# A change to a kernel

A Trainium2 kernel in raw Bass. Each change is traced through the code before it is run; then its result is given, and at the end why.

## The inputs

From the reference program:

~~~python
D_MODEL = 1024
BATCH = 1
SEQ = 512
DEPTH = 2
DEC_BATCH = 1
DEC_SEQ = 32
PAST_LEN = 1024
CHUNK = 64
KEY_BLOCK = 16
N_AB = (DEPTH + 1) // 2
N_C = DEPTH // 2
D_A = D_MODEL
P_A = 64
H_A = D_A // P_A
N_A = 128
G_A = 2
CONV_K = 4
CONV_DIM_A = D_A + 2 * G_A * N_A
H_B = 4
DK_B = D_MODEL // 2 // H_B
DV_B = D_MODEL // H_B
GLA_LOWRANK = 16
GLA_GATE_NORM = 16.0
HGRN_EXPAND = 128
H_C = D_MODEL // HGRN_EXPAND
DK_C = HGRN_EXPAND
DV_C = D_MODEL // H_C
D_C = H_C * DK_C
D_FF = 2816
EPS = 1e-6
TINY = 1e-30
IN_AB = D_A + CONV_DIM_A + H_A + 2 * H_B * DK_B + 2 * H_B * DV_B + GLA_LOWRANK
IN_C = 2 * D_C + 2 * H_C * DV_C
F32 = jnp.float32
kernel_name = 'hybrid_ssd_gla_hgrn2_macaron_stream'
~~~

The reference program's inputs, by name, type and shape:

~~~text
x_prompt: float32 [1, 512, 1024]
x_sample: float32 [1, 32, 1024]
state_ssm: float32 [1, 1, 16, 64, 128]
state_conv: float32 [1, 1, 3, 1536]
state_gla: float32 [1, 1, 4, 128, 256]
state_hgrn: float32 [1, 1, 8, 128, 128]
norm_ffn1: float32 [2, 1024]
ffn1_w_gu: float32 [2, 1024, 5632]
ffn1_w_down: float32 [2, 2816, 1024]
norm_mix: float32 [2, 1024]
ab_w_in: float32 [1, 1024, 5664]
ssm_conv_w: float32 [1, 4, 1536]
ssm_conv_b: float32 [1, 1536]
ssm_dt_bias: float32 [1, 16]
ssm_a_log: float32 [1, 16]
ssm_d: float32 [1, 16]
ssm_norm_w: float32 [1, 1024]
gla_w_gk: float32 [1, 16, 512]
gla_b_gk: float32 [1, 512]
gla_norm_w: float32 [1, 256]
ab_w_out: float32 [1, 2048, 1024]
c_w_in: float32 [1, 1024, 4096]
hgrn_lb_logits: float32 [1, 1024]
hgrn_norm_w: float32 [1, 128]
c_w_out: float32 [1, 1024, 1024]
norm_ffn2: float32 [2, 1024]
ffn2_w_gu: float32 [2, 1024, 5632]
ffn2_w_down: float32 [2, 2816, 1024]
norm_final: float32 [1024]
~~~

## The kernel

This version passes the check below. Parts that the changes do not touch are left out, as marked.

~~~python
from contextlib import ExitStack
import concourse.bass as bass
from concourse import mybir
F = mybir.dt.float32
FR = mybir.dt.float32r
I32 = mybir.dt.int32
ALU = mybir.AluOpType
ACT = mybir.ActivationFunctionType
ds = bass.ds
P = 128
D = 1024
KT = D // P
TP, TS = 512, 32
T = TP + TS
HT = T // 2
CH = 128
NC = TP // CH
TPAD = TP + CH
FF = 2816
FT = FF // P
GROUPS = [(0, 12), (12, 10)]
NXT = 12
HA, PA = 16, 64
# ... lines 24 to 26 left out
CREDIT = 4
TREE = [64, 32, 16, 8, 4, 2, 1]
LV = len(TREE) + 1
V_F1, V_MIX, V_F2, V_FIN, V_CW, V_CB, V_SN = 0, 16, 32, 48, 56, 104, 116
V_GN, V_HN, V_BG, V_LB = 128, 130, 131, 135
NV = 143
NORM_COL = [V_F1, V_MIX, V_F2, V_F1 + 8, V_MIX + 8, V_F2 + 8, V_FIN]
FIRST = 3
def dense_plan():
    phases, rows = [], []
# ... lines 37 to 39 left out
    def ffn(tag):
        for g, (_, nf) in enumerate(GROUPS):
            phase(f"{tag}_up{g}", 2 * nf, KT)
            phase(f"{tag}_down{g}", KT, nf)
# ... lines 44 to 57 left out
def build(nc, a, o):
    phases, unit_rows = dense_plan()
    plan = {name: (u, n, k) for name, u, n, k in phases}
    with ExitStack() as ctx:
        def sem(name):
            return ctx.enter_context(nc.semaphore(name))
        def at(name, shape, offset, dt=F):
            return nc.alloc_sbuf_tensor_at(name, [P] + list(shape), dt, offset=offset)
        def place(name, shape, where, dt=F):
            off, n = where[0], 4
            for s in shape:
                n *= s
            where[0] += (n + 63) // 64 * 64
            assert where[0] <= nc.sbuf_usable_end, (name, where[0], nc.sbuf_usable_end)
            return at(name, shape, off, dt)
        w = [(nc.sbuf_base + 63) // 64 * 64]
        H = place("H", [KT, T], w)
        XH = place("XH", [KT, T], w, FR)
        XL = place("XL", [KT, T], w, FR)
        raw_at = [w[0] + s * 12 * P * 4 for s in range(4)]
        raw = [place(f"raw{s}", [12, P], w) for s in range(4)]
        whi = [place(f"whi{s}", [12, P], w, FR) for s in range(2)]
        wlo = [place(f"wlo{s}", [12, P], w, FR) for s in range(2)]
        RS = place("RS", [T], w)
# ... lines 82 to 84 left out
        ACC = place("ACC", [T], w)
        assert 2 * T >= D
        ident = place("ident", [P], w)
        ones = place("ones", [P], w)
        vec = place("vec", [NV], w)
        cst = place("cst", [36], w)
        LB = place("LB", [4, KT], w)
        eps = place("eps", [1], w)
        TRI = place("TRI", [P], w)
        MASK = place("MASK", [5, P], w)
        free = w[0]
# ... lines 96 to 110 stand in the diff
        keep_ab = w[0]
        XC = place("XC", [NXT, T], w)
        YH = at("YH", [KT, T], keep_ab, FR)
        keep_sz = w[0]
# ... lines 115 to 125 left out
        XCC = place("XCC", [NXT, CH], w)
        DCC = place("DCC", [CH], w)
# ... lines 128 to 132 left out
        XD = place("XD", [D], w)
        HSIO = at("HSIO", [KT, P], w[0])
        XDE = place("XDE", [D], w)
        BT = place("BT", [2 * P], w)
        CBM = place("CBM", [2, CH], w)
        LM = place("LM", [4, 4, CH], w)
        EP = place("EP", [KT, CH], w)
# ... lines 140 to 146 left out
        SEL = [at(f"SEL{q}", [4, P], raw_at[q] + 8 * P * 4) for q in range(4)]
        SELP = place("SELP", [KT, P], w)
# ... lines 149 to 166 left out
        ON = place("ON", [KT, T], w)
# ... lines 168 to 177 left out
        PD = ctx.enter_context(nc.psum_tensor("PD", [P, 4, 512], F))
        PM = ctx.enter_context(nc.psum_tensor("PM", [P, 4, 512], F))
# ... lines 180 to 185 left out
        names = """hi_ready lo_ready unit_done pair_read consts_made rows_landed vec_psum vec_ready x_psum h_ready
            xh_ready xl_ready sq_ready acc_done ms_ready rs_ready gate_scaled silu_done act_made ah_ready al_ready
            lowrank_landed lb_in lb_exp small_landed masks_made conv_ready xc_ready z_scaled sz_ready
            dt_abs dt_exp dt_plus dt_log last_rows last_psum last_copied last_stored d_psum selectors
            chunk_copied chunk_turned chunk_dct end_psum end_diff end_exp x_scaled cb_psum cb_masked
            cum_psum cum_diff decay_exp decay_made spread_psum spread_exp y_psum y_gated y_squared y_mean y_rstd
            y_weighted yh_ready yl_ready state_psum state_new h0_psum h0_landed h0_ready hout_psum hout_copied
# ... lines 193 to 203 stand in the diff
            engines[e].wait_ge(s, value)
            if not isinstance(value, int):
                engines[e].sem_inc(passed[e], 1)
        def states_out(e):
            e.wait_ge(S["last_stored"], 32)
            e.wait_ge(S["hout_stored"], 64)
        def loop(e, lo, hi, body):
            if hi - lo >= 2:
                with engines[e].Fori(lo, hi) as i:
                    body(i)
            elif hi - lo == 1:
                body(lo)
# ... lines 216 to 232 stand in the diff
            def columns(name, view, start=0, end=None):
                u0, n, k = plan[name]
                def body(i):
                    for b in range(4):
                        s = (u0 + b) % 4
                        load(u0 + 4 * i + b, s, view(b, i), k).then_inc(raw_landed[s], 16)
                loop("sp", start, n // 4 if end is None else end, body)
            def ffn(tag, gu, down):
                gu = gu.rearrange("(k p) n -> p k n", p=P)
                for g, (f0, nf) in enumerate(GROUPS):
                    columns(f"{tag}_up{g}", lambda b, i: gu[:, :, ds(i * (2 * P) + ((b % 2) * FF + (f0 + b // 2) * P), P)])
                    dn = down[f0 * P:(f0 + nf) * P, :].rearrange("(k p) n -> p k n", p=P)
                    columns(f"{tag}_down{g}", lambda b, i: dn[:, :, ds(i * (4 * P) + b * P, P)])
# ... lines 246 to 254 left out
            load(u, u % 4, win[:, :, COL_DT:COL_DT + HA], KT, HA, 0).then_inc(raw_landed[u % 4], 16)
            load(u, u % 4, win[:, :, COL_LR:COL_LR + 16], KT, 16, 32).then_inc(S["lowrank_landed"], 16)
            columns("ab_xbc", plain(win, COL_XBC), 0, 1)
            sp.wait_ge(S["h_ready"], 2 * KT)
            sp.dma_start(WGK[32:48, :], a["gla_w_gk"][0]).then_inc(S["small_landed"], 16)
            sp.dma_start(DTW[0:HA, 7, 0:1], a["ssm_dt_bias"].rearrange("o h -> h o")).then_inc(S["small_landed"], 16)
            sp.dma_start(DTW[0:HA, 7, 1:2], a["ssm_a_log"].rearrange("o h -> h o")).then_inc(S["small_landed"], 16)
            sp.dma_start(D16[32:48, 0:1], a["ssm_d"].rearrange("o h -> h o")).then_inc(S["small_landed"], 16)
            ssm = "o b (m e) p n -> (e p) (o b m) n"
            for e in range(2):
                sp.dma_start(H0[e * PA:(e + 1) * PA, :, :], a["state_ssm"].rearrange(ssm, e=2)[e * PA:(e + 1) * PA]).then_inc(S["h0_landed"], 16)
# ... lines 266 to 268 left out
            sp.wait_ge(S["last_copied"], 1)
            sp.dma_start(o["conv_p"].rearrange("o b r (c p) -> (o b r c) p", p=P), CLST[0:36, :]).then_inc(S["last_stored"], 16)
            sp.dma_start(o["conv_s"].rearrange("o b r (c p) -> (o b r c) p", p=P), CLST[36:72, :]).then_inc(S["last_stored"], 16)
            columns("ab_outy", plain(wy, 0), 1)
            for k, (dst, src) in enumerate(((o["ssm_p"], HIO), (o["ssm_s"], HSIO))):
                sp.wait_ge(S["hout_copied"], k + 1)
                for e in range(2):
                    sp.dma_start(dst.rearrange(ssm, e=2)[e * PA:(e + 1) * PA], src[e * PA:(e + 1) * PA, :, :]).then_inc(S["hout_stored"], 16)
            u0 = plan["ab_heads"][0]
            def gla(h):
                for b, col in enumerate([ds(h * P + COL_Q, P), ds(h * P + COL_K, P),
                                         ds(h * (2 * P) + COL_V, P), ds(h * (2 * P) + (COL_V + P), P)]):
                    s = (u0 + b) % 4
                    load(u0 + 4 * h + b, s, win[:, :, col], KT).then_inc(raw_landed[s], 16)
            loop("sp", 0, 4, gla)
            columns("ab_g", plain(win, COL_G))
            columns("ab_outo", plain(wo, 0))
            ffn("l0f2", a["ffn2_w_gu"][0], a["ffn2_w_down"][0])
            ffn("l1f1", a["ffn1_w_gu"][1], a["ffn1_w_down"][1])
# ... lines 288 to 299 stand in the diff
        def _(pool):
            pool.sem_inc(S["lo_ready"], CREDIT)
            pool.memset(rows[:, :, :], 0.0).then_inc(S["consts_made"], 1)
# ... lines 303 to 308 stand in the diff
            pool.drain().then_inc(S["consts_made"], 1)
            pool.memset(TRI[:, :], 1.0)
            pool.memset(MASK[:, :, :], 0.0)
            pool.drain()
            pool.affine_select(out=TRI[:, :], in_=TRI[:, :], compare_op=ALU.is_ge, fill=0.0, base=0,
                               pattern=[[1, P]], channel_multiplier=-1)
            for n, hf in enumerate(TREE[2:]):
# ... lines 316 to 352 left out
            for name, u0, n, k in phases:
# ... lines 354 to 364 left out
                if name in ("ab_heads", "c_heads"):
                    lo(u0, 0, k)
                    lo(u0 + 1, 0, k)
                    if name == "ab_heads":
                        pool.wait_ge(S["unit_done"], u0 + CREDIT)
                        states_out(pool)
                        scan_consts(GM)
                    else:
                        pool.wait_ge(S["h_ready"], 5 * KT)
# ... lines 374 to 382 left out
        def _(act):
            A = act.activation
            def logs_set():
                act.preload_act_table_set("natural_log_exp_and_others")
            def hi(ps, i, k):
                hold("act", raw_landed[ps % 4], 16 * i + 16 * (ps // 4 + 1))
                if ps == plan["ab_small"][0]:
                    act.wait_ge(S["lowrank_landed"], 16)
                hold("act", S["unit_done"], 4 * i + (ps - 1 + CREDIT))
                A(whi[ps % 2][:, 0:k, :], raw[ps % 4][:, 0:k, :], ACT.Copy).then_inc(S["hi_ready"], 1)
            def run(name, evac):
                u0, n, k = plan[name]
                steps = max(n // 4, 1)
                def body(i):
                    for b in range(min(4, n)):
                        hi(u0 + b + 2, i, k)
                        evac(i, b)
                loop("act", 0, steps - 1, body)
                i = steps - 1
                for b in range(min(4, n)):
                    ahead = u0 + 4 * i + b + 2
                    if ahead < len(unit_rows):
                        hi(ahead, 0, unit_rows[ahead])
                    evac(i, b)
            def x_out(e, m, final=False):
# ... lines 408 to 418 stand in the diff
            hidden = [0]
            def ffn(tag, e, final=False):
                for g, (f0, nf) in enumerate(GROUPS):
                    base = hidden[0]
                    def up(i, b):
                        if b % 2 == 0:
                            hold("act", S["gate_scaled"], 2 * i + (base + b // 2 + 1))
                            A(TG[:, :], TG[:, :], ACT.Silu).then_inc(S["silu_done"], 1)
                        else:
                            hold("act", S["act_made"], 2 * i + (base + b // 2 + 1))
# ... lines 429 to 450 stand in the diff
                hold("act", S["conv_ready"], 4 * i + (b + 1))
                A(XC[:, ds(4 * i + b, 1), 0:TP].rearrange("p a t -> p (a t)"), CV[b % 2][:, 0:TP], ACT.Silu)
                A(XC[:, ds(4 * i + b, 1), TP:T].rearrange("p a t -> p (a t)"), CV[b % 2][:, TP + 3:T + 3], ACT.Silu)
                act.drain().then_inc(S["xc_ready"], 1)
            run("ab_xbc", xbc)
            def dt_exps():
                act.wait_ge(S["dt_abs"], 1)
                A(DTW[0:HA, 2, :], DTW[0:HA, 1, :], ACT.Exp, scale=-1.0)
                A(DTW[0:HA, 7, 2:3], DTW[0:HA, 7, 1:2], ACT.Exp)
                act.drain().then_inc(S["dt_exp"], 1)
            def dt_log():
                act.wait_ge(S["dt_plus"], 1)
                A(DTW[0:HA, 4, :], DTW[0:HA, 3, :], ACT.Ln).then_inc(S["dt_log"], 1)
            def small_copies():
                act.wait_ge(S["last_psum"], 1)
                A(CLST[:, :], PM[:, 2, 0:P], ACT.Copy).then_inc(S["last_copied"], 1)
# ... lines 467 to 668 left out
            def gate(i, b):
                hold("act", S["g_scaled"], 4 * i + (b + 1))
                A(GS[:, :], GG[:, :], ACT.Silu).then_inc(S["gs_ready"], 1)
                hold("act", S["go_made"], 4 * i + (b + 1))
                A(tile(GOH, 4 * i + b), GG[:, :], ACT.Copy).then_inc(S["goh_ready"], 1)
            run("ab_g", gate)
            run("ab_outo", lambda i, b: x_out(2, 4 * i + b))
            rms(2)
            ffn("l0f2", 3)
            ffn("l1f1", 4)
            heads("c_heads", 8, CM, 4, 1.0, 12)
# ... lines 680 to 690 stand in the diff
            def run(name, evac):
                u0, n, _ = plan[name]
                def body(i):
                    for b in range(min(2, n)):
                        hold("dve", S["unit_done"], 2 * i + (u0 + b + 1 + CREDIT))
                        evac(2 * i + b, u0 + b, b)
                loop("dve", 0, max(n // 2, 1), body)
            def x_out(e, m, final=False):
                if not final:
# ... lines 700 to 706 stand in the diff
                dve.memset(ACC[:, :], 0.0)
                dve.drain().then_inc(S["acc_done"], 1)
            def residual(e, scale, with_x, final=False):
                def evac(m, ps, b):
                    STT(two(tile(H, m)), pair(ps), scale, two(tile(H, m)), ALU.mult, ALU.add)
# ... lines 712 to 717 stand in the diff
            def ffn(tag, e, final=False):
                dve.wait_ge(S["rs_ready"], e)
                for g, (f0, nf) in enumerate(GROUPS):
                    base = hidden[0]
                    def up(u, ps, b):
                        if b == 0:
                            TT(two(TG[:, :]), pair(ps), two(RS[:, :]), ALU.mult).then_inc(S["gate_scaled"], 1)
                            dve.drain().then_inc(S["pair_read"], 1)
                            return
                        TT(two(TU[:, :]), pair(ps), two(RS[:, :]), ALU.mult)
                        dve.drain().then_inc(S["pair_read"], 1)
                    u0, n, _ = plan[f"{tag}_up{g}"]
                    def body(i):
                        for b in range(2):
                            hold("dve", S["unit_done"], 2 * i + (u0 + b + 1 + CREDIT))
                            up(None, u0 + b, b)
                        hold("dve", S["silu_done"], i + (base + 1))
                        TT(AV[:, :], TG[:, :], TU[:, :], ALU.mult).then_inc(S["act_made"], 1)
                        dve.drain()
                        hold("dve", S["ah_ready"], i + (base + 1))
                        TT(tile(AL, i), AV[:, :], tile(AH, i).bitcast(F), ALU.subtract).then_inc(S["al_ready"], 1)
                        dve.drain()
                    loop("dve", 0, nf, body)
# ... lines 741 to 749 stand in the diff
            dve.drain()
            TT(LB[:, 1, :], LB[:, 1, :], LB[:, 2, :], ALU.mult)
            dve.drain()
# ... lines 753 to 766 stand in the diff
            dve.memset(XE[1][:, 0:3], 0.0)
            dve.wait_ge(S["masks_made"], 1)
            dve.wait_ge(S["rs_ready"], 2)
            def small(m, ps, b):
                TT(two(DTG[0:64, :]), pair(ps)[0:64], two(RS[0:64, :]), ALU.mult)
                dve.drain().then_inc(S["pair_read"], 1)
            run("ab_small", small)
            def xbc(m, ps, b):
# ... lines 775 to 782 left out
                for k in range(1, 4):
                    dve.drain()
                    last = STT(cv[:, :], e[:, k:k + T + 3], vec[:, ds(m + (V_CW + NXT * k), 1)], cv[:, :], ALU.mult, ALU.add)
                last.then_inc(S["conv_ready"], 1)
# ... lines 787 to 792 left out
            def z(m, ps, b):
                TT(two(tile(SZ, m)), pair(ps), two(RS[:, :]), ALU.mult).then_inc(S["z_scaled"], 1)
                dve.drain().then_inc(S["pair_read"], 1)
            d = [DTW[0:HA, n, :] for n in range(7)]
            def dt_abs():
# ... lines 798 to 800 left out
                STT(d[1], d[0], -1.0, d[0], ALU.mult, ALU.max).then_inc(S["dt_abs"], 1)
            def dt_plus():
                dve.wait_ge(S["dt_exp"], 1)
                TSC(d[3], d[2], 1.0, None, ALU.add).then_inc(S["dt_plus"], 1)
# ... lines 805 to 922 left out
            def heads(name, nh, m, g0, weights, first):
# ... lines 924 to 1027 left out
                def out(j):
                    dve.wait_ge(S["o_rstd"], j + g0 + 1)
                    for v in range(nv):
                        dst = ON[:, 2 * j + v, :] if gla else m["o"][:, v, :]
# ... lines 1032 to 1084 left out
            dve.wait_ge(S["rs_ready"], 2)
# ... lines 1086 to 1088 left out
            def gate(m, ps, b):
                TT(two(GG[:, :]), pair(ps), two(RS[:, :]), ALU.mult).then_inc(S["g_scaled"], 1)
                dve.drain().then_inc(S["pair_read"], 1)
                hold("dve", S["gs_ready"], m + 1)
                TT(GG[:, :], GS[:, :], tile(ON, m), ALU.mult).then_inc(S["go_made"], 1)
# ... lines 1094 to 1096 left out
                dve.drain().then_inc(S["gol_ready"], 1)
            run("ab_g", gate)
            clear_acc()
            run("ab_outo", residual(2, 1.0, True))
            ffn("l0f2", 3)
            ffn("l1f1", 4)
            dve.wait_ge(S["rs_ready"], 5)
            heads("c_heads", 8, CM, 4, V_HN, 2)
# ... lines 1105 to 1115 stand in the diff
            def unit(ps, i, k, rh, rl, before=None):
                hold("pe", S["lo_ready"], 2 * i + (ps + 1 + CREDIT))
                hold("pe", S["pair_read"], 2 * i + (ps - 1 + CREDIT))
                for r in range(k):
                    for p, (wt, x) in enumerate(((whi, rh), (whi, rl), (wlo, rh))):
                        if before:
                            before(p, r)
                        for s in range(2):
                            last = mm(PD[:, 2 * (ps % 2) + s, 0:HT], wt[ps % 2][:, r, :], x[:, r, s * HT:(s + 1) * HT],
                                      start=(p == 0 and r == 0), stop=(p == 2 and r == k - 1))
                last.then_inc(S["unit_done"], 1)
            def run(name, rh, rl, before=None, after_first=None):
                u0, n, k = plan[name]
                unit(u0, 0, k, rh, rl, before)
                if after_first:
                    after_first()
                if n > 1:
                    unit(u0 + 1, 0, k, rh, rl)
                    run_rest(name, rh, rl)
            def run_rest(name, rh, rl):
                u0, n, k = plan[name]
                loop("pe", 1, n // 2, lambda i: (unit(u0, i, k, rh, rl), unit(u0 + 1, i, k, rh, rl)))
            def unit_rows(ps, r0, r1, k, rh, rl):
                if r0 == 0:
                    pe.wait_ge(S["lo_ready"], ps + 1 + CREDIT)
                    pe.wait_ge(S["pair_read"], ps - 1 + CREDIT)
                for r in range(r0, r1):
                    for p, (wt, x) in enumerate(((whi, rh), (whi, rl), (wlo, rh))):
                        for s in range(2):
                            last = mm(PD[:, 2 * (ps % 2) + s, 0:HT], wt[ps % 2][:, r, :], x[:, r, s * HT:(s + 1) * HT],
                                      start=(p == 0 and r == 0), stop=(p == 2 and r == k - 1))
                if r1 == k:
                    last.then_inc(S["unit_done"], 1)
            def parts_of(hs, ls, hbase, lbase):
                def before(p, r):
                    if p < 2:
# ... lines 1152 to 1189 stand in the diff
                for m in range(KT):
                    last = pe.transpose(PM[:, bank + m // 4, (m % 4) * P:(m % 4 + 1) * P], src(m), ident[:, :])
                last.then_inc(S[signal], 1)
            def ssd_inputs():
                pe.wait_ge(S["last_rows"], 1)
                pe.transpose(PM[:, 2, 0:P], XLAST[:, :], ident[:, :]).then_inc(S["last_psum"], 1)
                pe.wait_ge(S["selectors"], 1)
                pe.wait_ge(S["small_landed"], 64)
                for m in range(KT):
                    last = mm(PM[:, 3, m:m + 1], SELP[32:48, m, :], D16[32:48, 0:1], start=True, stop=True)
                last.then_inc(S["d_psum"], 1)
                pe.wait_ge(S["rs_ready"], 2)
# ... lines 1202 to 1204 left out
            def chunk(c, n, state=HS):
# ... lines 1206 to 1210 left out
                pe.transpose(PM[:, 2, 2 * P:3 * P], DCC[:, :], ident[:, :]).then_inc(S["chunk_turned"], 1)
                for h in range(HA):
                    last = mm(PD[:, h // 4, (h % 4) * CH:(h % 4 + 1) * CH], SEL[h // 4][0:64, h % 4, :], DCC[0:64, :], start=True, stop=True)
                    if h % 4 == 3:
                        last.then_inc(S["cum_psum"], 1)
                hold("pe", S["chunk_dct"], c + 1)
                mm(PM[:, 2, 384:384 + HA], ones[32:48, :], CE[32:48, :], start=True, stop=True).then_inc(S["end_psum"], 1)
                hold("pe", S["y_rstd"], c + 1)
                for g in range(2):
                    last = mm(PM[:, 3, g * CH:(g + 1) * CH], XCC[:, KT + g, :], XCC[:, KT + 2 + g, :], start=True, stop=True)
                last.then_inc(S["cb_psum"], 1)
                hold("pe", S["x_scaled"], c + 1)
                for m in range(KT):
                    last = mm(PM[:, m // 4, (m % 4) * CH:(m % 4 + 1) * CH], SELP[0:64, m, :], DCC[0:64, :], start=True, stop=True)
                last.then_inc(S["spread_psum"], 1)
# ... lines 1226 to 1228 left out
                for h in range(HA):
# ... lines 1230 to 1232 left out
                    last = mm(PD[e * PA:(e + 1) * PA, m // 4, (m % 4) * CH:(m % 4 + 1) * CH], XD[:, h * PA:(h + 1) * PA],
# ... lines 1234 to 1236 left out
                for g in range(2):
                    last = mm(PM[:, g, :], BT[0:n, g * P:(g + 1) * P], XDE[0:n, g * 512:(g + 1) * 512], start=True, stop=True)
                last.then_inc(S["state_psum"], 1)
                hold("pe", S["y_squared"], c + 1)
                for g in range(2):
                    for m in range(4):
                        last = mm(PM[:, 3, (2 + g) * CH:(3 + g) * CH], ones[:, :], EP[:, 4 * g + m, :], start=(m == 0), stop=(m == 3))
# ... lines 1244 to 1254 left out
            def heads(name, nh, m, g0, t0, ahead, before=None, after_first=None):
# ... lines 1256 to 1259 left out
                def logits(j):
                    if gla:
                        pe.wait_ge(S["wg_copied"], j + 1)
                        for e in range(2):
                            last = mm(PM[:, e, 0:HT], m["wg"][32:48, 0:P], DTG[32:48, e * HT:(e + 1) * HT], start=True, stop=True)
# ... lines 1265 to 1281 left out
                def tree(j):
                    g = j + g0
                    pe.wait_ge(S["turned_read"], (nv + 1) * j + (t0 + nv + 1))
                    for n in range(LV):
# ... lines 1286 to 1290 left out
                        if n < 2:
                            for k in range(TP // (2 * hf)):
                                t = 2 * hf * k
                                p = t % CH
                                last = mm(PM[p:p + hf, n % 2, t + hf:t + 2 * hf], m["xl"][:, n, t:t + hf], m["xl"][:, n, t + hf:t + 2 * hf],
                                          start=True, stop=True)
                        else:
# ... lines 1298 to 1300 left out
                            last = mm(PM[0:TS, 2 + n % 2, 0:TS], l[:, TP:T], r[:, TP:T], start=True, stop=True)
                        last.then_inc(S["level_psum"], 1)
                def products(j):
                    pe.wait_ge(S["level_placed"], LV * (j + g0) + LV)
                    per = 4 // nv
                    for c in range(NC + 1):
                        last = mm(PM[:, c // per, (c % per) * nv * P:(c % per + 1) * nv * P], kt[:, c, :], vt[:, c, :], start=True, stop=True)
                    last.then_inc(S["kv_psum"], 1)
                def outputs(j):
                    pe.wait_ge(S["s_ready"], j + g0 + 1)
                    qe = m["qe"][:, j % 2, :]
                    for v in range(nv):
# ... lines 1313 to 1319 left out
                        last = mm(PM[:, 2, v * TS:(v + 1) * TS], si[:, vs], qe[:, TP:T], start=False, stop=True)
                    last.then_inc(S["o_psum"], 1)
                def squares(j):
                    pe.wait_ge(S["o_copied"], j + g0 + 1)
                    for e in range(2):
                        for v in range(nv):
                            last = mm(PM[:, 2 + e, 0:HT], ones[:, :], m["sq"][:, v, e * HT:(e + 1) * HT], start=(v == 0), stop=(v == nv - 1))
# ... lines 1327 to 1361 left out
            ffn("l1f1", 3)
            def first_outs():
                for b in range(2):
                    for r0, r1 in ((0, KT - 2), (KT - 2, KT - 1)):
                        pe.wait_ge(S["head_out"], 4 + r1 + 1)
                        unit_rows(plan["c_out"][0] + b, r0, r1, KT, COH, COL)
            heads("c_heads", 8, CM, 4, 12, first_outs, x_parts(4), lambda: (mean_square(4), pe.wait_ge(S["rs_ready"], 5)))
            pe.wait_ge(S["head_out"], 13)
# ... lines 1370 to 1385 stand in the diff
          "c_w_out", "norm_ffn2", "ffn2_w_gu", "ffn2_w_down", "norm_final"]
OUTPUTS = [("y_p", (1, 512, 1024)), ("y_s", (1, 32, 1024)),
           ("ssm_p", (1, 1, 16, 64, 128)), ("conv_p", (1, 1, 3, 1536)), ("gla_p", (1, 1, 4, 128, 256)), ("hgrn_p", (1, 1, 8, 128, 128)),
# ... lines 1389 to 1404 left out
~~~

## The check

Each version is built for the chip and then run in the instruction-level simulator with its race detector on. The run must end, and the outputs must be finite and agree with the reference within bounds. A version can fail by a data race, a semaphore race, a deadlock, NaN or inf, wrong values, a read of memory that it has not written, or a refusal by the build. The simulator fills memory that was never written with NaN and refuses most reads of bytes that still belong to an earlier tile.

## Change 1, to the kernel above

~~~diff
--- before.py
+++ after.py
@@ -96,15 +96,19 @@
         w = [free]
         xin = place("xin", [NC + 1, D], w)
         rows = place("rows", [3, P], w)
-        w = [free]
-        YF = place("YF", [KT, TPAD], w)
-        yout = place("yout", [2, D], w)
+        SSQ = place("SSQ", [NC + 1], w)
+        RCOL = place("RCOL", [NC + 1], w)
+        DG = place("DG", [NC + 1, P], w)
+        SQX = place("SQX", [D], w)
         w = [free]
         AH = place("AH", [12, T], w, FR)
         AL = place("AL", [12, T], w, FR)
         TG = place("TG", [T], w)
         TU = place("TU", [T], w)
         AV = place("AV", [T], w)
+        YF = place("YF", [2, T], w)
+        yout = place("yout", [NC + 1, D], w)
+        YRS = place("YRS", [NC + 1], w)
         w = [free]
         DTG = place("DTG", [T], w)
         WGK = place("WGK", [512], w)
@@ -193,11 +197,11 @@
             hout_stored scan_consts_made st_ready last_taken wg_copied gk_psum pre_act forget_made logs_made b_ready e1_ready
             kd_diff kd_exp kd_ready gk_read v_taken tree_diff tree_exp tree_made turned turned_read level_psum level_placed
             kv_psum s_ready o_psum o_copied o_mean o_rstd o_scaled oh_ready head_out s0_landed sp_stored ss_stored
-            g_scaled gs_ready go_made goh_ready gol_ready y_ready yt_psum yt_copied yc_read""".split()
+            g_scaled gs_ready go_made goh_ready gol_ready yt_psum yt_copied rows_late vec_late late_ready ssq_clear rs_col rs_diag rs_psum yf_ready y_col y_rs y_scaled ya_scaled""".split()
         S = {n: sem(n) for n in names}
         raw_landed = [sem(f"raw_landed{s}") for s in range(4)]
-        x_landed = [sem(f"x_landed{s}") for s in range(2)]
-        y_stored = [sem(f"y_stored{s}") for s in range(2)]
+        x_landed = [sem(f"x_landed{s}") for s in range(5)]
+        y_stored = sem("y_stored")
         passed = {e: sem(f"waits_passed_{e}") for e in ("sp", "act", "dve", "pe", "pool")}
         engines = {"sp": nc.sync, "act": nc.scalar, "dve": nc.vector, "pe": nc.tensor, "pool": nc.gpsimd}
         def hold(e, s, value):
@@ -216,17 +220,16 @@
         block = ctx.enter_context(nc.Block())
         @block.sync
         def _(sp):
+            xp = a["x_prompt"].rearrange("b (c t) d -> t (b c) d", t=CH)
+            sp.dma_start(xin[0:TS, NC, :], a["x_sample"].rearrange("b t d -> (b t) d")).then_inc(x_landed[4], 16)
+            for q in range(4):
+                sp.dma_start(xin[:, 0:NC, 2 * P * q:2 * P * q + 2 * P], xp[:, :, 2 * P * q:2 * P * q + 2 * P]).then_inc(x_landed[q], 16)
             sp.wait_ge(S["consts_made"], 1)
             for col, name, pat, n in [
-                    (V_F1, "norm_ffn1", "l (c p) -> (l c) p", 16), (V_MIX, "norm_mix", "l (c p) -> (l c) p", 16),
-                    (V_F2, "norm_ffn2", "l (c p) -> (l c) p", 16), (V_FIN, "norm_final", "(c p) -> c p", 8),
-                    (V_CW, "ssm_conv_w", "o k (c p) -> (o k c) p", 48), (V_CB, "ssm_conv_b", "o (c p) -> (o c) p", 12),
-                    (V_SN, "ssm_norm_w", "o (c p) -> (o c) p", 8), (V_GN, "gla_norm_w", "o (c p) -> (o c) p", 2),
+                    (V_GN, "gla_norm_w", "o (c p) -> (o c) p", 2),
                     (V_HN, "hgrn_norm_w", "o (c p) -> (o c) p", 1), (V_BG, "gla_b_gk", "o (c p) -> (o c) p", 4),
                     (V_LB, "hgrn_lb_logits", "o (c p) -> (o c) p", 8), (2 * P, "state_conv", "o b r (c p) -> (o b r c) p", 36)]:
-                sp.dma_start(rows[col % P:col % P + n, col // P, :], a[name].rearrange(pat, p=P)).then_inc(S["rows_landed"], 16)
-            sp.dma_start(xin[:, 0:NC, :], a["x_prompt"].rearrange("b (c t) d -> t (b c) d", t=CH)).then_inc(x_landed[0], 16)
-            sp.dma_start(xin[0:TS, NC, :], a["x_sample"].rearrange("b t d -> (b t) d")).then_inc(x_landed[1], 16)
+                sp.dma_start(rows[col % P:col % P + n, col // P, :], a[name].rearrange(pat, p=P)).then_inc(S["rows_late"], 16)
             def load(u, slot, src, k, n=P, dst=0):
                 hold("sp", S["lo_ready"], u + 1)
                 return sp.dma_start(raw[slot][:, 0:k, dst:dst + n], src)
@@ -288,12 +291,11 @@
             columns("c_heads", lambda b, h: cin[:, :, ds(h * P + b * D, P)])
             columns("c_out", plain(cout, 0))
             ffn("l1f2", a["ffn2_w_gu"][1], a["ffn2_w_down"][1])
-            for c in range(NC + 1):
-                sp.wait_ge(S["yt_copied"], c + 1)
+            for k, c in enumerate((0, 1, 2, NC)):
+                sp.wait_ge(S["y_scaled"], k + 1)
                 dst = o["y_p"][0, c * CH:(c + 1) * CH, :] if c < NC else o["y_s"][0]
-                sp.dma_start(dst, yout[0:CH if c < NC else TS, c % 2, :]).then_inc(y_stored[c % 2], 16)
-            sp.wait_ge(y_stored[0], 48)
-            sp.wait_ge(y_stored[1], 32)
+                sp.dma_start(dst, yout[0:CH if c < NC else TS, c, :]).then_inc(y_stored, 16)
+            sp.wait_ge(y_stored, 16 * (NC + 1))
             sp.wait_ge(S["sp_stored"], 16 * 13)
             sp.wait_ge(S["ss_stored"], 16 * 13)
         @block.gpsimd
@@ -303,6 +305,7 @@
             pool.memset(ident[:, :], 0.0)
             pool.memset(ones[:, :], 1.0)
             pool.memset(eps[:, :], EPS)
+            pool.memset(SSQ[:, :], 1.0)
             pool.drain()
             pool.affine_select(out=ident[:, :], in_=ident[:, :], compare_op=ALU.not_equal, fill=1.0, base=0,
                                pattern=[[-1, P]], channel_multiplier=1)
@@ -408,11 +411,11 @@
                 hold("act", S["h_ready"], m + (e * KT + 1))
                 if not final:
                     A(tile(XH, m), tile(H, m), ACT.Copy, scale=vec[:, ds(m + NORM_COL[e], 1)]).then_inc(S["xh_ready"], 1)
-                hold("act", S["acc_done"], m + (9 * e + 1))
+                hold("act", S["acc_done"], m + (9 * e - 8))
                 A(SQ[:, :], tile(H, m), ACT.Square).then_inc(S["sq_ready"], 1)
             def rms(e):
                 logs_set()
-                act.wait_ge(S["ms_ready"], e + 1)
+                act.wait_ge(S["ms_ready"], e)
                 A(two(LR[:, :]), PM[:, 0:2, 0:HT], ACT.Ln, scale=1.0 / D, bias=eps[:, 0:1])
                 act.drain()
                 A(RS[:, :], LR[:, :], ACT.Exp, scale=-0.5).then_inc(S["rs_ready"], 1)
@@ -429,22 +432,87 @@
                             A(tile(AH, 2 * i + b // 2), AV[:, :], ACT.Copy).then_inc(S["ah_ready"], 1)
                     run(f"{tag}_up{g}", up)
                     hidden[0] += nf
+                    if g and final:
+                        last_outs(f"{tag}_down{g}", e)
+                        return
                     run(f"{tag}_down{g}", (lambda i, b: x_out(e, 4 * i + b, final)) if g else (lambda i, b: None))
                 rms(e)
+            def turned_out(m):
+                act.wait_ge(S["yt_psum"], m + 1)
+                A(yout[:, :, m * P:(m + 1) * P], PM[:, 2 * (m % 2):2 * (m % 2) + 2, :].rearrange("p s t -> p (s t)")[:, 0:5 * P]
+                  .rearrange("p (c k) -> p c k", c=NC + 1), ACT.Copy).then_inc(S["yt_copied"], 1)
+            def last_outs(name, e):
+                u0, n, k = plan[name]
+                logs_set()
+                for m in range(n):
+                    if u0 + m + 2 < len(unit_rows):
+                        hi(u0 + m + 2, 0, k)
+                    x_out(e, m, True)
+                    if m:
+                        turned_out(m - 1)
+                act.wait_ge(S["y_col"], 1)
+                A(YRS[:, 0:NC], PM[:, 1, 2 * P:2 * P + NC], ACT.Ln, scale=1.0 / D, bias=eps[:, 0:1])
+                A(YRS[0:TS, NC:NC + 1], PM[0:TS, 1, 2 * P + NC:2 * P + NC + 1], ACT.Ln, scale=1.0 / D, bias=eps[0:TS, 0:1])
+                turned_out(n - 1)
+                act.drain()
+                A(YRS[:, 0:NC], YRS[:, 0:NC], ACT.Exp, scale=-0.5)
+                A(YRS[0:TS, NC:NC + 1], YRS[0:TS, NC:NC + 1], ACT.Exp, scale=-0.5)
+                act.drain().then_inc(S["y_rs"], 1)
+                act.wait_ge(S["y_rs"], 1)
+                A(yout[:, 3, :], yout[:, 3, :], ACT.Copy, scale=YRS[:, 3:4]).then_inc(S["ya_scaled"], 1)
+                act.wait_ge(S["ya_scaled"], 1)
+                act.dma_start(o["y_p"][0, 3 * CH:4 * CH, :], yout[:, 3, :]).then_inc(y_stored, 16)
             act.sem_inc(S["xc_ready"], 2)
+            act.wait_ge(S["consts_made"], 1)
+            for col, name, pat, n in [
+                    (V_F1, "norm_ffn1", "l (c p) -> (l c) p", 16), (V_MIX, "norm_mix", "l (c p) -> (l c) p", 16),
+                    (V_F2, "norm_ffn2", "l (c p) -> (l c) p", 16), (V_FIN, "norm_final", "(c p) -> c p", 8),
+                    (V_CW, "ssm_conv_w", "o k (c p) -> (o k c) p", 48), (V_CB, "ssm_conv_b", "o (c p) -> (o c) p", 12),
+                    (V_SN, "ssm_norm_w", "o (c p) -> (o c) p", 8)]:
+                act.dma_start(rows[col:col + n, 0, :], a[name].rearrange(pat, p=P)).then_inc(S["rows_landed"], 16)
+            logs_set()
             act.wait_ge(S["vec_psum"], 1)
-            A(vec[:, 0:P], PM[:, 2, 0:P], ACT.Copy)
-            A(vec[:, P:NV], PM[:, 2, P:NV], ACT.Copy)
-            A(cst[:, :], PM[:, 2, 2 * P:2 * P + 36], ACT.Copy)
+            A(vec[:, 0:P], PD[:, 2, 0:P], ACT.Copy)
             act.drain().then_inc(S["vec_ready"], 1)
+            def first_x(m):
+                act.wait_ge(S["h_ready"], m + 1)
+                A(XH[:, m, :], H[:, m, :], ACT.Copy, scale=vec[:, V_F1 + m:V_F1 + m + 1]).then_inc(S["xh_ready"], 1)
+            def first_w(u):
+                act.wait_ge(raw_landed[u], 16)
+                A(whi[u][:, 0:KT, :], raw[u][:, 0:KT, :], ACT.Copy).then_inc(S["hi_ready"], 1)
+            def token_squares(c):
+                act.drain()
+                n = CH if c < NC else TS
+                A(SQX[0:n, :], xin[0:n, c, :], ACT.Square, accum_out=SSQ[0:n, c:c + 1])
+            act.wait_ge(S["vec_ready"], 1)
+            for m in range(3):
+                first_x(m)
+            for q in range(5):
+                act.wait_ge(x_landed[q], 16)
+            token_squares(0)
+            first_x(3)
+            first_w(0)
+            token_squares(1)
+            first_x(4)
+            token_squares(2)
+            first_x(5)
+            token_squares(3)
+            first_w(1)
+            token_squares(4)
+            first_x(6)
+            act.drain()
+            A(RCOL[:, :], SSQ[:, :], ACT.Ln, scale=1.0 / D, bias=eps[:, 0:1])
+            first_x(7)
+            act.drain()
+            A(RCOL[:, :], RCOL[:, :], ACT.Exp, scale=-0.5).then_inc(S["rs_col"], 1)
+            act.wait_ge(S["rs_psum"], 1)
+            A(RS[:, :], PM[:, 0:2, :].rearrange("p s t -> p (s t)")[:, 0:T], ACT.Copy).then_inc(S["rs_ready"], 1)
+            act.wait_ge(S["vec_late"], 1)
+            A(vec[:, P:NV], PM[:, 2, 0:NV - P], ACT.Copy)
+            A(cst[:, :], PM[:, 2, P:P + 36], ACT.Copy)
+            act.drain().then_inc(S["late_ready"], 1)
             act.wait_ge(S["lb_in"], 1)
             A(LB[:, 1, :], LB[:, 0, :], ACT.Exp).then_inc(S["lb_exp"], 1)
-            for u in range(2):
-                act.wait_ge(raw_landed[u], 16)
-                A(whi[u][:, 0:KT, :], raw[u][:, 0:KT, :], ACT.Copy).then_inc(S["hi_ready"], 1)
-            for m in range(KT):
-                x_out(0, m)
-            rms(0)
             ffn("l0f1", 1)
             run("ab_small", lambda i, b: None)
             def xbc(i, b):
@@ -680,11 +748,6 @@
             run("c_out", lambda i, b: x_out(5, 4 * i + b))
             rms(5)
             ffn("l1f2", 6, final=True)
-            for c in range(NC + 1):
-                act.wait_ge(S["yt_psum"], c + 1)
-                if c >= 2:
-                    act.wait_ge(y_stored[c % 2], 16 * (c // 2))
-                A(yout[:, c % 2, :], PM[:, 2 * (c % 2):2 * (c % 2) + 2, :].rearrange("p s t -> p (s t)"), ACT.Copy).then_inc(S["yt_copied"], 1)
         @block.vector
         def _(dve):
             TT, STT, TSC = dve.tensor_tensor, dve.scalar_tensor_tensor, dve.tensor_scalar
@@ -700,7 +763,7 @@
                     hold("dve", S["xh_ready"], m + (e * KT + 1))
                     STT(tile(XL, m), tile(H, m), vec[:, ds(m + NORM_COL[e], 1)], tile(XH, m).bitcast(F),
                         ALU.mult, ALU.subtract).then_inc(S["xl_ready"], 1)
-                hold("dve", S["sq_ready"], m + (e * KT + 1))
+                hold("dve", S["sq_ready"], m + (e * KT - 7))
                 TT(ACC[:, :], ACC[:, :], SQ[:, :], ALU.add)
                 dve.drain().then_inc(S["acc_done"], 1)
             def clear_acc():
@@ -712,6 +775,10 @@
                     dve.drain().then_inc(S["pair_read"], 1)
                     if with_x:
                         dve.sem_inc(S["h_ready"], 1)
+                        if final:
+                            if m >= 2:
+                                dve.wait_ge(S["yt_psum"], m - 1)
+                            TSC(YF[:, m % 2, :], H[:, m, :], vec[:, V_FIN + m:V_FIN + m + 1], None, ALU.mult).then_inc(S["yf_ready"], 1)
                         x_out(e, m, final)
                 return evac
             hidden = [0]
@@ -741,9 +808,31 @@
                     hidden[0] += nf
                     if g:
                         clear_acc()
+                    if g and final:
+                        u0 = plan[f"{tag}_down{g}"][0]
+                        for m in range(KT):
+                            dve.wait_ge(S["unit_done"], u0 + m + 1 + CREDIT)
+                            residual(e, 0.5, True, True)(m, u0 + m, m % 2)
+                        return
                     run(f"{tag}_down{g}", residual(e, 0.5, g == 1, final))
             dve.sem_inc(S["pair_read"], CREDIT)
+            def take_x(m):
+                dve.wait_ge(S["x_psum"], m + 1)
+                dve.tensor_copy(H[:, m, :], PM[:, 2 * (m % 2):2 * (m % 2) + 2, :].rearrange("p s t -> p (s t)")[:, 0:T])
+                dve.drain().then_inc(S["h_ready"], 1)
+            take_x(0)
             dve.wait_ge(S["vec_ready"], 1)
+            for m in range(KT):
+                if m < KT - 1:
+                    take_x(m + 1)
+                dve.wait_ge(S["xh_ready"], m + 1)
+                STT(XL[:, m, :], H[:, m, :], vec[:, V_F1 + m:V_F1 + m + 1], XH[:, m, :].bitcast(F),
+                    ALU.mult, ALU.subtract).then_inc(S["xl_ready"], 1)
+            dve.wait_ge(S["rs_col"], 1)
+            for c in range(NC + 1):
+                TSC(DG[:, c, :], ident[:, :], RCOL[:, c:c + 1], None, ALU.mult)
+            dve.drain().then_inc(S["rs_diag"], 1)
+            dve.wait_ge(S["late_ready"], 1)
             TT(LB[:, 0, :], vec[:, V_LB:V_LB + KT], vec[:, V_LB:V_LB + KT], ALU.subtract).then_inc(S["lb_in"], 1)
             dve.wait_ge(S["lb_exp"], 1)
             dve.reciprocal(LB[:, 2, :], LB[:, 1, :])
@@ -753,14 +842,6 @@
             TT(LB[:, 2, :], LB[:, 1, :], LB[:, 1, :], ALU.subtract)
             dve.drain()
             TSC(LB[:, 3, :], LB[:, 2, :], -1.0, 1.0, ALU.mult, ALU.add)
-            clear_acc()
-            for m in range(KT):
-                dve.wait_ge(S["x_psum"], m + 1)
-                b = 2 * (m % 2)
-                dve.tensor_copy(H[:, m, 0:TP], PM[:, b, :])
-                dve.tensor_copy(H[:, m, TP:T], PM[:, b + 1, 0:TS])
-                dve.drain().then_inc(S["h_ready"], 1)
-                x_out(0, m)
             ffn("l0f1", 1)
             dve.memset(XLAST[:, :], 0.0)
             dve.memset(XE[0][:, 0:3], 0.0)
@@ -1105,11 +1186,10 @@
             clear_acc()
             run("c_out", residual(5, 1.0, True))
             ffn("l1f2", 6, final=True)
-            dve.wait_ge(S["rs_ready"], 7)
-            dve.memset(YF[:, :, T:TPAD], 0.0)
-            for m in range(KT):
-                STT(YF[:, m, 0:T], H[:, m, :], vec[:, V_FIN + m:V_FIN + m + 1], RS[:, :], ALU.mult, ALU.mult)
-            dve.drain().then_inc(S["y_ready"], 1)
+            dve.wait_ge(S["y_rs"], 1)
+            for c in (0, 1, 2, NC):
+                n = CH if c < NC else TS
+                TSC(yout[0:n, c, :], yout[0:n, c, :], YRS[0:n, c:c + 1], None, ALU.mult).then_inc(S["y_scaled"], 1)
         @block.tensor
         def _(pe):
             mm = pe.matmul
@@ -1152,38 +1232,79 @@
                         pe.wait_ge((hs, ls)[p], (hbase, lbase)[p] + r + 1)
                 return before
             def mean_square(e):
-                pe.wait_ge(S["acc_done"], 9 * e + 9)
+                pe.wait_ge(S["acc_done"], 9 * e)
                 for s in range(2):
                     last = mm(PM[:, s, 0:HT], ones[:, :], ACC[:, s * HT:(s + 1) * HT], start=True, stop=True)
                 last.then_inc(S["ms_ready"], 1)
             def x_parts(e):
                 return parts_of(S["xh_ready"], S["xl_ready"], e * KT, e * KT)
             hidden = [0]
-            def ffn(tag, e):
-                for g, (_, nf) in enumerate(GROUPS):
+            def turn_out(m):
+                pe.wait_ge(S["yf_ready"], m + 1)
+                if m >= 2:
+                    pe.wait_ge(S["yt_copied"], m - 1)
+                b = 2 * (m % 2)
+                for c in range(NC):
+                    pe.transpose(PM[:, b, c * P:(c + 1) * P], YF[:, m % 2, c * CH:(c + 1) * CH], ident[:, :])
+                pe.transpose(PM[0:TS, b + 1, 0:P], YF[:, m % 2, TP:T], ident[:, :]).then_inc(S["yt_psum"], 1)
+            def ffn(tag, e, start=0, final=False):
+                for g, (_, nf) in list(enumerate(GROUPS))[start:]:
                     if g == 0:
                         run(f"{tag}_up{g}", XH, XL, x_parts(e), lambda: mean_square(e))
                     else:
                         run(f"{tag}_up{g}", XH, XL)
-                    run(f"{tag}_down{g}", AH, AL, parts_of(S["ah_ready"], S["al_ready"], hidden[0], hidden[0]))
+                    before = parts_of(S["ah_ready"], S["al_ready"], hidden[0], hidden[0])
+                    if g and final:
+                        u0 = plan[f"{tag}_down{g}"][0]
+                        for m in range(KT):
+                            unit(u0 + m, 0, nf, AH, AL, None if m else before)
+                            if m:
+                                turn_out(m - 1)
+                    else:
+                        run(f"{tag}_down{g}", AH, AL, before)
                     hidden[0] += nf
             pe.sem_inc(S["unit_done"], CREDIT)
             pe.wait_ge(S["consts_made"], 2)
-            pe.wait_ge(S["rows_landed"], 16 * 12)
-            for n in range(3):
-                last = pe.transpose(PM[:, 2, n * P:(n + 1) * P], rows[:, n, :], ident[:, :])
-            last.then_inc(S["vec_psum"], 1)
-            pe.wait_ge(S["vec_ready"], 1)
-            pe.wait_ge(x_landed[0], 16)
-            pe.wait_ge(x_landed[1], 16)
-            for m in range(KT):
+            pe.wait_ge(S["rows_landed"], 16 * 7)
+            pe.transpose(PD[:, 2, 0:P], rows[:, 0, :], ident[:, :]).then_inc(S["vec_psum"], 1)
+            pe.wait_ge(x_landed[4], 16)
+            def turn_x(m):
+                if m % 2 == 0:
+                    pe.wait_ge(x_landed[m // 2], 16)
                 if m >= 2:
                     pe.wait_ge(S["h_ready"], m - 1)
                 b = 2 * (m % 2)
                 for c in range(NC):
                     pe.transpose(PM[:, b, c * P:(c + 1) * P], xin[:, c, m * P:(m + 1) * P], ident[:, :])
                 mm(PM[:, b + 1, 0:TS], xin[0:TS, NC, m * P:(m + 1) * P], ident[0:TS, 0:TS], start=True, stop=True).then_inc(S["x_psum"], 1)
-            ffn("l0f1", 0)
+            def first_row(r):
+                pe.wait_ge(S["xh_ready"], r + 1)
+                pe.wait_ge(S["xl_ready"], r + 1)
+                unit_rows(0, r, r + 1, KT, XH, XL)
+            def rms_columns():
+                pe.wait_ge(S["h_ready"], KT)
+                pe.wait_ge(S["rs_diag"], 1)
+                for c in range(NC):
+                    mm(PM[:, 0, c * P:(c + 1) * P], ones[:, :], DG[:, c, :], start=True, stop=True)
+                mm(PM[:, 1, 0:TS], ones[0:TS, :], DG[0:TS, NC, 0:TS], start=True, stop=True).then_inc(S["rs_psum"], 1)
+                pe.wait_ge(S["rows_late"], 16 * 5)
+                for n in range(2):
+                    last = pe.transpose(PM[:, 2, n * P:(n + 1) * P], rows[:, n + 1, :], ident[:, :])
+                last.then_inc(S["vec_late"], 1)
+            for m in range(6):
+                turn_x(m)
+            first_row(0)
+            turn_x(6)
+            first_row(1)
+            turn_x(7)
+            for r in range(2, KT):
+                first_row(r)
+            rms_columns()
+            unit(1, 0, KT, XH, XL)
+            run_rest("l0f1_up0", XH, XL)
+            run("l0f1_down0", AH, AL, parts_of(S["ah_ready"], S["al_ready"], 0, 0))
+            hidden[0] += GROUPS[0][1]
+            ffn("l0f1", 0, 1)
             run("ab_small", XH, XL, x_parts(1), lambda: mean_square(1))
             run("ab_xbc", XH, XL)
             def turn_state(src, bank, signal):
@@ -1370,16 +1491,13 @@
             for b in range(2):
                 unit_rows(plan["c_out"][0] + b, KT - 1, KT, KT, COH, COL)
             run_rest("c_out", COH, COL)
-            ffn("l1f2", 5)
-            mean_square(6)
-            pe.wait_ge(S["y_ready"], 1)
+            ffn("l1f2", 5, 0, True)
+            turn_out(KT - 1)
+            pe.wait_ge(S["acc_done"], 9 * 6)
             for c in range(NC + 1):
-                if c >= 2:
-                    pe.wait_ge(S["yt_copied"], c - 1)
-                b = 2 * (c % 2)
-                for m in range(KT):
-                    last = pe.transpose(PM[:, b + m // 4, (m % 4) * P:(m % 4 + 1) * P], YF[:, m, c * CH:(c + 1) * CH], ident[:, :])
-                last.then_inc(S["yt_psum"], 1)
+                n = CH if c < NC else TS
+                last = mm(PM[0:n, 1, 2 * P + c:2 * P + c + 1], ACC[:, c * CH:c * CH + n], ones[:, 0:1], start=True, stop=True)
+            last.then_inc(S["y_col"], 1)
 INPUTS = ["x_prompt", "x_sample", "state_ssm", "state_conv", "state_gla", "state_hgrn", "norm_ffn1", "ffn1_w_gu",
           "ffn1_w_down", "norm_mix", "ab_w_in", "ssm_conv_w", "ssm_conv_b", "ssm_dt_bias", "ssm_a_log", "ssm_d",
           "ssm_norm_w", "gla_w_gk", "gla_b_gk", "gla_norm_w", "ab_w_out", "c_w_in", "hgrn_lb_logits", "hgrn_norm_w",
~~~

### Trace

1. The hunks in order.
 - Buffers: `SSQ`, `RCOL`, `DG`, `SQX` go after `rows`; `YF` becomes `[2, T]`, and `yout` `[NC + 1, D]` and `YRS` go after `AV`.
 - Semaphores: `y_ready`, `yc_read` go; `rows_late`, `vec_late`, `late_ready`, `ssq_clear`, `rs_col`, `rs_diag`, `rs_psum`, `yf_ready`, `y_col`, `y_rs`, `y_scaled`, `ya_scaled` come. `x_landed` has 5, `y_stored` one.
 - SP: x is loaded first in five DMAs; only the late rows stay; four output stores at the end.
 - Pool: `SSQ` is set to 1.0.
 - ACT: `acc_done` and `ms_ready` counts fall by one round; `last_outs`, `turned_out`, early row DMAs, `first_x`, `first_w`, `token_squares` are added.
 - DVE: `take_x`, `DG`, the `YF` product in `residual`, an unrolled last down phase, and scaling of `yout`.
 - PE: `turn_out`, `turn_x`, `first_row`, `rms_columns`, and `y_col` sums in PM bank 1.

2. Space and aliasing. `xin` 20480 + `rows` 1536 + 64 + 64 + `DG` 2560 + `SQX` 4096 = 28800 bytes from `free`, under `AH` and the start of `AL`. ACT writes `AH` only after `rs_psum` and `vec_late`, which follow PE's last reads of `DG` and `rows`. `AL` is written after `ah_ready`, long after ACT's `SQX` writes. `AH` to `YRS` is 83648 bytes; the printed places below `free` give roughly 115 KB, so the limit is not close. Whether a head buffer with a pending store lies under `yout` is in left-out lines and is not guessed.

3. Start-up constants. Can ACT's accumulator write into `SSQ` pass Pool's memset? ACT waits only `consts_made` 1 directly, but then `vec_psum`, which PE gives after `consts_made` 2, behind Pool's drain. Closed. `rows_landed` gets seven DMAs, 112, and PE waits `16 * 7`; `rows_late` gets five, 80. The early rows end at column 124, all in `rows[:, 0]`; the late ones lie in 1 and 2.

4. Interleave of the x turns. PE runs `turn_x` 0 to 5, then `first_row(0)`. `turn_x(5)` waits `h_ready` 4, that is `take_x(3)`, done in DVE's trip m=2 after `XL[1]`, which needs `xh_ready` 2; ACT gives three of those before it turns to the squares. `first_row(0)` waits `lo_ready` 5, hence `first_w(0)`, which follows `first_x(3)` with `h_ready` 4. ACT's `first_x(5)` needs `turn_x(5)`, which precedes `first_row(0)`. `first_x(6)` needs `turn_x(6)`, after `first_row(0)`, whose weights are made by then. `first_x(7)` needs `turn_x(7)`, after `first_row(1)`. No cycle.

5. Banks at the start. The vec transpose is in PD bank 2, read by ACT before `vec_ready`; `first_row` writes PD banks 0 and 1, and `unit(1)` writes 2 and 3 only after many `xh_ready` waits. `turn_x(m)` reuses its PM pair after `h_ready` m-1. `rms_columns` waits `h_ready` 8, so all PM reads by DVE are over. ACT reads banks 0 and 1 while PE writes bank 2: different banks.

6. Values. `SSQ` columns hold sums over D; `token_squares` drains first, so reuse of `SQX` is ordered. Partitions 32 to 127 of the last column keep 1.0, so Ln is finite. `RCOL` is read by its Exp after a drain. `ones` times a diagonal broadcasts the reciprocal root to every partition. Correct.

7. Shifted counts. The first `clear_acc` is now in `l0f1`, giving 1; eight sums bring 9. For e=1, ACT waits m+1, DVE waits `sq_ready` m+1, and `mean_square(1)` waits 9. `rms(1)` waits `ms_ready` 1. At e=6 the last sum gives 54. These agree. `first_x` gives eight `xh_ready`, and `first_w` two `hi_ready`, as the later counts need. `unit(1)` and `run_rest("l0f1_up0")` cover units 1 onward.

8. Last down phase, cycles. Trip m: PE does `unit(u0+m)`, then `turn_out(m-1)`, which needs `yf_ready` m and, for index j=m-1>=2, `yt_copied` j-1. DVE m waits `unit_done`, makes `h_ready`, waits `yt_psum` m-1, writes `YF`, then needs ACT's square. ACT m waits `unit_done` through `hi`, squares, then copies `turned_out(m-1)`. At m=0, 3 and 7 every wait points to earlier work. No deadlock. `YF[m%2]` is reused after `yt_psum` m-1, so its earlier read is complete.

9. `turned_out` reads all 128 partitions of the second bank, columns 0 to 127, although `turn_out` writes only `PM[0:TS, b + 1, 0:P]`. Were the others ever written? `mean_square` wrote bank 1 and `squares` wrote `PM[:, 2 + e, 0:HT]`, hence bank 3. Stale but written, and never stored, since the output uses `yout[0:TS, NC]`. Closed.

10. The `y_col` sums. PE runs `turn_out(KT - 1)`, then `pe.wait_ge(S["acc_done"], 9 * 6)`, then writes `PM[0:n, 1, 2 * P + c:...]`. Bank 1 belongs to `turn_out(6)`, whose reader is ACT's `turned_out(6)`: banks 0 and 1, flat columns 0:640, thus bank 1 columns 0 to 127. Is that copy finished first? `turn_out(7)` waits `yt_copied` 6, which covers copies 0 to 5 only. `acc_done` 54 comes from DVE after `sq_ready` for m=7. In ACT's trip m=7 the order is `x_out(e, m, True)` and then `turned_out(m - 1)`, so that increment is made before copy 6 starts. `yf_ready` 8 needs no ACT copy of index 6. No wait on `yt_copied` 7 stands anywhere before the matmuls.

11. Do the two accesses really meet? The bytes are disjoint: columns 0 to 127 against 256 to 260. The bank is the same and the partitions overlap. The Trainium skill's PSUM page states that a TensorE write and a ScalarE read in one bank and quadrant collide even at disjoint columns, and that guarding must be by bank. In time, the copy of 640 elements starts right after the last square, beside DVE's 544-element add of similar length, so bank 1 is read at the end of the copy, about when PE is released. The overlap is plausible, and nothing excludes it.

12. The tail. ACT reads the sums after `y_col`, drains between Ln and Exp, and signals `y_rs` after a drain that also covers `turned_out(7)`. DVE scales chunks 0, 1, 2 and the sample; ACT scales chunk 3, waits `ya_scaled`, and stores. `y_stored` is awaited only at its full 80. Closed.

13. Weighing. Start-up, counts and the unrolled phase hold. The one fault is step 10: PE's write into PM bank 1 is unordered with ACT's `turned_out(6)` read of that bank. The forecast is a PSUM bank conflict in the race class; the remaining doubt is that the columns are disjoint, which a byte-wise detector would let pass.

Verdict before the run: it fails with a data race (chance of passing: 36 in 100).

### Result

The version failed with a data race.

~~~text
PsumBankConflict: PSUM bank conflict (core 0): PE WRITE(PM) and the earlier Activation READ(PM) both use PSUM bank 5, partitions 0-31, and nothing orders them: the earlier instruction is Activation instruction #1158 and engine PE is only synchronized with Activation instructions through #1157.
Prior Instruction I-4669 : ACT Activation wait:S[yt_psum]>=7 out=[dt.float32@yout_85_set+768:[[5120, 128], [1024, 5], [1, 128]]] in=[dt.float32@PM_set:[[2048, 128], [1, 640]], 0, 1, 0] func=ActivationFunctionType.Copy  update:S[yt_copied]++1
Current Instruction I-17829 :  PE Matmult wait:S[acc_done]>=54 out=[dt.float32@PM_set+768:[[2048, 128], [1, 1]]] in=[dt.float32@ones_66_set:[[128, 128], [1, 1]], dt.float32@ACC_64_set:[[544, 128], [1, 128]]] start_tensor_calc=True stop_tensor_calc=True tile_size=(128, 128) tile_position=(0, 0) 
~~~

## Trying a fix

Step 10 found this fault. PSUM bank 5 is PM bank 1: the earlier read, Activation #1158, waits `yt_psum` 7, so it is `turned_out(6)`; the Matmult waits only `acc_done` 54. PE lacks a wait for `yt_copied` 7 before its `y_col` sums.

~~~diff
--- before.py
+++ after.py
@@ -1495,4 +1495,5 @@
             turn_out(KT - 1)
             pe.wait_ge(S["acc_done"], 9 * 6)
+            pe.wait_ge(S["yt_copied"], KT - 1)
             for c in range(NC + 1):
                 n = CH if c < NC else TS
~~~

The seventh `yt_copied` comes from `turned_out(6)`, so the sums in bank 1 now follow its read. ACT makes that copy before it waits `y_col`, and its own wait, `yt_psum` 7, was met by `turn_out(6)`: no cycle. The eighth increment follows `y_col`, hence follows the new wait. The scaling and stores of `yout` behind the old stop are not yet proven by a run; their waits look complete, so passing is likely. Chance of passing: 88 in 100.

The patched version passed the check.

The pass confirms that waiting `yt_copied` 7 orders the sums after the copy that read bank 1, and that the scaling and stores behind the old stop run clean; no run was made on a chip. It cures the fault with the count needed and no more. No other printed place shows the slip.

## Why change 1 failed

The deciding rule is on the Trainium skill's PSUM page: two engines must be ordered by bank and quadrant, and disjoint columns are no excuse. Before the change no output copy read PM during the last down phase; the transposes came after `y_ready`, which followed `rs_ready` 7 and so the sums of `mean_square(6)`.

A chip would be exposed: the page reports error 1004 and mostly wrong data for colliding readers when accesses overlap. Whether they overlap in time was not run.

The trace in hindsight. Step 10 decided it, with the right pair and the right missing wait; step 11 gave the rule by bank. The result settles the doubt in step 13: the checker tracks banks, and disjoint columns do not excuse the pair. Step 2's estimate of the space and the question of the head buffers, which it left open, rested on left-out lines: the printed places below `free` alone come to about 111 KB; the patched version keeps that layout and passes, which settles both for the simulator. Step 8 is wrong in one detail: in the last two trips the test `u0 + m + 2 < len(unit_rows)` skips `hi`, so ACT there waits for `h_ready` in `x_out` instead; no cycle comes of it.

To carry over. When an access is put into spare columns of a PSUM bank, check that it is ordered against every other engine's access to that bank in the same 32-partition quadrants, whatever the columns, and count which copy the semaphore value really includes.
